# A change to a kernel

A Trainium2 kernel in raw Bass. Each change is traced through the code before it is run; then its result is given, and at the end why.

## The inputs

From the reference program:

~~~python
D_MODEL = 1024
BATCH = 1
SEQ = 512
DEPTH = 1
POOL_WINDOWS = (2, 4, 8, 16)
POOL_GROUPS = len(POOL_WINDOWS)
POOL_GROUP_W = 128
POOL_W = POOL_GROUPS * POOL_GROUP_W
N_HEADS = 8
HEAD_DIM = 64
N_KV_GROUPS = 2
HEADS_PER_GROUP = N_HEADS // N_KV_GROUPS
ATTN_W = N_HEADS * HEAD_DIM
KV_W = N_KV_GROUPS * HEAD_DIM
N_KV_SLOTS = 6
N_NSA_BRANCHES = 3
CMP_BLOCK = 32
CMP_STRIDE = 16
CMP_HIDDEN = 128
SEL_BLOCK = 64
N_SELECT = 16
WINDOW = 512
QUERY_CHUNK = 16
ROPE_THETA = 500000.0
ROT_DIM = HEAD_DIM // 4
N_MERGE = 2
D_FF = 2816
CONV_WIDTH = 3
IN_W = POOL_W + ATTN_W + N_KV_SLOTS * KV_W + N_HEADS * N_NSA_BRANCHES + N_MERGE * D_MODEL
RMS_EPS = 1e-6
NEG_INF = -1e30
SEL_FORCE = 1e9
CHUNK = 64
EPS = 1e-6
GDN_HEADS = 4
GDN_DK = 128
GDN_DV = 128
GDN_CONV = 4
ATT_HEADS = 8
ATT_DH = 64
ATT_BAND = 9
REL_CLIP = 128
FFN_CONV = 3
KEY_A = GDN_HEADS * GDN_DK
VAL_A = GDN_HEADS * GDN_DV
WIDTH_B = ATT_HEADS * ATT_DH
D_IN = sum(IN_SIZES)
CONV_A = 2 * KEY_A + VAL_A
def setup_inputs(seed=0):
    out = dict(first_inputs(seed))
    for name, value in second_inputs(seed + 1).items():
        if name != "x":
            out[name + "_2"] = value
    return out
def setup_inputs(seed=0):
    import zlib
    import numpy as np
    out = dict(_drawn_inputs(seed))
    spreads = {}
    factors = {'q_norm_g': 8.0,
     'k_norm_g': 8.0,
     'cmp_pe': 3.353,
     'conv_b': 8.0,
     'norm_mix_w_2': 6.161,
     'gdn_norm_w_2': 8.0,
     'norm_ffn_w_2': 15.711,
     'conv_ffn_b_2': 16.729,
     'norm_final_w_2': 7.487,
     'rel_bias_2': 4.087}
    for name, (base, spread) in spreads.items():
        noise = np.random.default_rng([zlib.crc32(name.encode()), seed]).standard_normal(out[name].shape)
        drawn = base * np.exp(spread * noise) if base else spread * noise
        out[name] = jnp.asarray(drawn.astype(out[name].dtype))
    for name, factor in factors.items():
        out[name] = (out[name] * factor).astype(out[name].dtype)
    return out
~~~

## The kernel

This version passes the check below. Parts that the changes do not touch are left out, as marked.

~~~python
from contextlib import ExitStack
import numpy as np
import concourse.bass as bass
from concourse import mybir
F32 = mybir.dt.float32
F32R = mybir.dt.float32r
I32 = mybir.dt.int32
ALU = mybir.AluOpType
ACT = mybir.ActivationFunctionType
AXX = mybir.AxisListType.X
P = 128
T = 512
D = 1024
DK = D // P
FF = 2816
FK = FF // P
NT = T // P
NH = 8
DH = 64
GH = 4
CH = 64
NCH = T // CH
NCMP = (T - 32) // 16 + 1
NEG = -1.0e30
EPS = 1e-6
CMP_PIECES = 8
SLOT = 11 * P
STAGES = [
# ... lines 29 to 32 left out
PIECES = 4
def fill_plan(steps):
    plan, total = {}, 0
    for name, n, num, den in steps:
        start = total
        for i in range(n):
            behind = start + num * (i + 1) // den
            plan[name, i] = (total, behind)
            total = behind
    return plan, total
# ... lines 43 to 49 left out
CONST = {}
# ... lines 51 to 56 left out
N_CONST = _at
PARAM = {}
# ... lines 59 to 64 left out
N_PARAM = _at
# ... lines 66 to 69 left out
    def put(name, value):
        at, n = CONST[name]
        c[:, at:at + n] = value
# ... lines 73 to 76 left out
    for half in (0, DH):
# ... lines 78 to 94 left out
    tok = (np.arange(NT)[None, :, None] * P + np.arange(P)[:, None, None])
# ... lines 96 to 102 left out
    for half in (0, DH):
# ... lines 104 to 107 left out
def lin(a, b, i):
    return a + b * i if isinstance(i, int) else i * b + a
class Chunk:
    def __init__(self, first, half, i, index, loop):
        self.first, self.half, self.i, self.index, self.loop = first, half, i, index, loop
        self.slot = first % 2
    def count(self, more=0):
        return lin(self.first + more, 2 * self.half, self.i)
    def loads(self):
        return lin(16 * (self.first // 2 + 1), 16 * self.half, self.i)
def units(eng, n):
    full = n // 2
    for j in range(2):
        yield 0, j
    if full > 2:
        with eng.Fori(1, full - 1) as i:
            for j in range(2):
                yield i, j
    for u in range(2 * (full - 1), n):
        yield u // 2, u % 2
def chunk_table():
    base, at, sizes = {}, 0, []
    for name, n, per, kt in STAGES:
        base[name] = at
        sizes += [kt] * (n * per)
        at += n * per
    return base, sizes
def two_blocks(nc, t_in, out):
    BASE, SIZES = chunk_table()
    INFO = {name: (n, per, kt) for name, n, per, kt in STAGES}
    NCHUNK = len(SIZES)
    def chunk(name, i, j, q=0):
        n, per, kt = INFO[name]
        local = per * j + q
        return Chunk(BASE[name] + local, per, i, lin(local, 2 * per, i), not isinstance(i, int))
    ctx = ExitStack()
    with ctx:
        kb = 1024
        base = -(-nc.sbuf_base // 512) * 512
        def sb(name, shape, dt, at):
            return nc.alloc_sbuf_tensor_at(name, shape, dt, offset=base + int(at))
        def sem(name):
            return ctx.enter_context(nc.semaphore(name))
        at = 0
# ... lines 152 to 154 left out
        X = sb("X", [P, DK, T], F32, at); at += DK * T * 4
# ... lines 156 to 164 left out
        def area(name, shape, dt, at_kb):
            n = 4 * int(np.prod(shape[1:]))
            assert at_kb * kb + n <= arena_size, (name, at_kb, n, arena_size)
            return sb(name, shape, dt, arena + at_kb * kb)
        def const(name, *shape):
            a, n = CONST[name]
            v = consts[:, a:a + n]
            if len(shape) == 2:
                v = v.rearrange("p (a b) -> p a b", a=shape[0])
            return v
        def param(name, a=0, n=None):
            at, size = PARAM[name]
            return params[:, at + a:at + a + (size - a if n is None else n)]
        gains = param("gain").rearrange("p (a b) -> p a b", b=1)
        ident, ones, halves = const("ident"), const("ones"), const("halves")
# ... lines 180 to 186 left out
        KC, VC, VS, VW, KS, KW, GT = range(8, 15)
# ... lines 188 to 225 left out
        p2a = area("p2a", [P, 17, T], F32, 0)
# ... lines 227 to 233 left out
        p_t = area("p_t", [P, GH, NT, P], F32, 58)
# ... lines 235 to 240 left out
        state = area("state", [P, 2, GH, P], F32, 88)
        u_new = area("u_new", [P, 2, GH, P], F32, 92)
# ... lines 243 to 255 left out
        w_t, uv = x_inv, a_t
        o_nat = p2a[:, 4:8, :].rearrange("p c (h d) -> p c h d", h=GH)
        o_sq = p2a[:, 8:12, :].rearrange("p c (h d) -> p c h d", h=GH)
        oa = area("oa", [P, 2, T], F32, 34)
# ... lines 260 to 274 left out
        banks = ctx.enter_context(nc.psum_tensor("banks", [P, 8, T], F32))
        ACC, BS, BT, BO = 0, 2, 4, 6
        POOLED = (BS + 1, BT + 1)
        def bank(n, shape=None):
            v = banks[:, n, :]
            return v.rearrange("p (a b) -> p a b", a=shape) if shape else v
        late1 = nc.dram_tensor("late1_scratch", (DK, 2, P, T), F32, kind="Internal").ap()
        late2 = nc.dram_tensor("late2_scratch", (6 + DK, 2, P, T), F32, kind="Internal").ap()
        rel_dram = nc.dram_tensor("rel_scratch", (NH, 640), F32, kind="Internal").ap()
# ... lines 284 to 334 left out
        class Attention:
            def __init__(self, b, pairs, per_tile, sm, p, pt, cols, o_hi, o_lo):
                self.pairs, self.per_tile = pairs, per_tile
                self.sm, self.p, self.pt, self.o_hi, self.o_lo = sm, p, pt, o_hi, o_lo
# ... lines 339 to 357 left out
        r_w, r_cp, r_ws, r_u, r_ds, r_s, r_o, r_ocp = (
            sem("r_" + x) for x in ("w", "cp", "ws", "u", "ds", "s", "o", "ocp"))
        f_dve, f_act, f_pe = sem("f_dve"), sem("f_act"), sem("f_pe")
        oa_h, oa_l = sem("oa_h"), sem("oa_l")
        LATE_BANK = (1, 1)
        block = ctx.enter_context(nc.Block())
        WITH_X = 4 * GH
        def corrected(k):
            return 2 * min(k + 1, WITH_X) + max(k + 1 - WITH_X, 0)
        def level(n):
            return const("level", 6, P)[:, n, :].unsqueeze(1).to_broadcast([P, NT, P])
        POOL_STEPS = [5 + gi for gi in range(4)]
        def pooling(eng, gi):
            step = [sum(POOL_STEPS[:gi])]
            def then(ins):
                step[0] += 1
                ins.then_inc(pooled, 1)
                eng.wait_ge(pooled, step[0])
            w, cur, u, d = 2 ** (gi + 1), 0, p1[:, gi, :], 1
            then(eng.tensor_copy(pool_pad[:, 0, 16:], u))
            while d < w:
                then(eng.tensor_tensor(pool_pad[:, 1 - cur, 16:], pool_pad[:, cur, 16:],
                                       pool_pad[:, cur, 16 - d:16 + T - d], ALU.add))
                cur, d = 1 - cur, 2 * d
            s, m = pool_pad[:, cur, :], pool_pad[:, 1 - cur, :]
            then(eng.tensor_scalar(m[:, 32:], s[:, 32:], 1.0 / w, None, ALU.mult))
            then(eng.tensor_tensor(m[:, 16:32], s[:, 16:32], const("count", 4, 16)[:, gi, :], ALU.mult))
            then(eng.tensor_tensor(u, m[:, 16:], u, ALU.subtract))
        def rows(half):
            return slice(half * DH, (half + 1) * DH)
        def ahead(c, q_kt):
            if c.loop:
                return Chunk(c.first + 2, c.half, c.i, None, True), q_kt
            n = c.count() + 2
            return (Chunk(n, 0, 0, None, False), SIZES[n]) if n < NCHUNK else (None, 0)
        def low(eng, c, kt):
            eng.wait_ge(hi_ready, c.count(1))
            eng.tensor_tensor(w_lo[:, c.slot, 0:kt * P], w_raw[:, c.slot, 0:kt * P],
                              w_hi[:, c.slot, 0:kt * P], ALU.subtract).then_inc(lo_ready, 1)
        def next_low(eng, name, i, j, q=0):
            c2, kt2 = ahead(chunk(name, i, j, q), INFO[name][2])
            if c2:
                low(eng, c2, kt2)
        def wait(eng, s, value):
            if not isinstance(value, int) or value > 0:
                eng.wait_ge(s, value)
        @block.sync
        def _(sp):
            def cmp_piece(e):
                sp.dma_start(cmp_w1.rearrange("p c (e n) -> p (c e) n", e=CMP_PIECES // 2)[:, e, :],
                             t_in["cmp_w1"][e]).then_inc(cmp_in, 16)
            def load(c, name, kt):
                wait(sp, lo_ready, c.count(-1))
                sp.dma_start(w_raw[:, c.slot, 0:kt * P], t_in["w_" + name][c.index]).then_inc(w_loaded[c.slot], 16)
            def store_late(b, late, stage, n):
                sp.wait_ge(filled[b], n + 1)
                sp.dma_start(late[n // 2, n % 2], stage[:, n % 2, :]).then_inc(late_stored[b][n % 2], 16)
            def late(name, b, scratch, stage):
                n = INFO[name][0]
                for c in range(n):
                    load(chunk(name, c // 2, c % 2), name, DK)
                    if c >= 3:
                        store_late(b, scratch, stage, c - 3)
            def merge(name, b, last, late_, scratch, stage, first_gate, sg):
                n = INFO[late_][0]
                def gates(m, j):
                    sp.dma_start(sg[:, j, :, :], scratch.rearrange("n a p t -> n p a t")[m + first_gate])\
                        .then_inc(gate_in[b][j], 16)
# ... lines 426 to 478 left out
            def lows(name, plan, total):
                state = [0]
                def serve(*at):
                    upto = (plan[at][0] if at else total) // PIECES
                    while state[0] < upto:
                        next_low(pool, name, state[0] // 2, state[0] % 2)
                        state[0] += 1
                return serve
# ... lines 487 to 540 left out
        def _(act):
            def high(c, kt):
                act.wait_ge(w_loaded[c.slot], c.loads())
                wait(act, chunk_done, c.count(-1))
                act.activation(w_hi[:, c.slot, 0:kt * P], w_raw[:, c.slot, 0:kt * P], ACT.Copy)\
                    .then_inc(hi_ready, 1)
            def next_high(name, i, j, q=0):
                c2, kt2 = ahead(chunk(name, i, j, q), INFO[name][2])
                if c2:
                    high(c2, kt2)
            def plain(name, behind_pair=None):
                for i, j in units(act, INFO[name][0]):
                    next_high(name, i, j)
                    if behind_pair and isinstance(i, int) and i == 0 and j == 1:
                        behind_pair()
            def late(name, plan, total):
                state = [0]
                def serve(*at):
                    upto = (plan[at][0] if at else total) // PIECES
                    while state[0] < upto:
                        next_high(name, state[0] // 2, state[0] % 2)
                        state[0] += 1
                return serve
            def logs_and_exps():
                act.preload_act_table_set("natural_log_exp_and_others")
            def norm(n):
                logs_and_exps()
                act.wait_ge(mean_done, n + 1)
                act.activation(rms_inv[:, :], bank(BS), ACT.Ln, bias=EPS, scale=1.0 / D).then_inc(ln_done, 1)
                act.wait_ge(ln_done, n + 1)
                act.activation(rms_inv[:, :], rms_inv[:, :], ACT.Exp, scale=-0.5).then_inc(inv_done, 1)
            def gained(n, m, j):
                if n < 4:
                    act.activation(h_hi[:, m, :], X[:, m, :], ACT.Copy, scale=gains[:, m + DK * n, :])\
                        .then_inc(hh_done, 1)
                wait(act, sum_done, m + (DK * n - 1))
                act.activation(sq_ring[:, j, :], X[:, m, :], ACT.Square).then_inc(sq_done, 1)
            def residual(name, n):
                for m in range(DK):
                    i, j = m // 2, m % 2
                    for q in range(INFO[name][1]):
                        next_high(name, i, j, q)
                    act.wait_ge(x_done, lin(DK * (n - 1) + j + 1, 2, i))
                    gained(n, lin(j, 2, i), j)
            def merge(name, b, sg, mt, mix_hi):
                for i, j in units(act, DK):
                    m = lin(j, 2, i)
                    act.wait_ge(gate_in[b][j], lin(16, 16, i))
                    act.activation(sg[:, j, :, :], sg[:, j, :, :], ACT.Sigmoid).then_inc(gate_sig[b], 1)
                    next_high(name, i, j)
                    act.wait_ge(mixed[b], lin(j + 1, 2, i))
                    act.activation(mix_hi[:, m, :], mt[:, 2, :], ACT.Copy).then_inc(mix_hh[b], 1)
            def ffn(name, b, steps):
                for i, j in units(act, FK):
                    next_high(name, i, j, 0)
                    act.wait_ge(conv_done[b], lin(steps * j + 4, 2 * steps, i))
                    act.activation(t_gate[:, j, :], t_gate[:, j, :], ACT.Silu).then_inc(silu_done[b], 1)
                    next_high(name, i, j, 1)
                    act.wait_ge(gated[b], lin(j + 1, 2, i))
                    act.activation(act_hi[:, lin(j, 2, i), :], t_gate[:, j, :], ACT.Copy).then_inc(act_hh[b], 1)
            def inverse_roots(tiles, sq, rt, s_sq, s_ms, s_ln, s_inv, s_used, scale, serve=None):
                def square(n):
                    wait(act, s_ms, n - 1)
                    act.activation(sq[:, n % 2, :], tiles[n], ACT.Square).then_inc(s_sq, 1)
# ... lines 605 to 645 left out
            def fetch(n, first):
                act.dma_start(p2b[:, first:first + 4, :].rearrange("p (n a) t -> p n a t", a=2),
                              late2[first // 2:first // 2 + 2].rearrange("n a p t -> p n a t"))\
                    .then_inc(qkv_in[n], 16)
# ... lines 650 to 659 left out
            def tables():
                act.wait_ge(start_step, 9)
                act.activation(rope[:, 1, :], angle[:, 1, :], ACT.Sin).then_inc(sin_done, 1)
                act.activation(rope[:, 0, :], angle[:, 2, :], ACT.Sin).then_inc(sin_done, 1)
                act.wait_ge(start_step, 11)
                act.dma_start(rel_dram, rel_ext[:, :]).then_inc(rel_stored, 16)
                act.dma_start(cmp_w2[:, :, :], t_in["cmp_w2"]).then_inc(cmp_in, 16)
                act.dma_start(pool_w[:, :, :], t_in["pool_w"]).then_inc(cmp_in, 16)
# ... lines 668 to 674 left out
            for v in range(2):
                serve("turn", v)
                act.wait_ge(turned[0], v + 1)
                act.activation(v1_nat[:, v, :, :], bank(BO + v, NT), ACT.Copy).then_inc(v_copied[0], 1)
            act.wait_ge(turned[0], 3)
            act.activation(gate_t[:, :, :], banks[:, BT, 0:NT * 24].rearrange("p (a b) -> p a b", a=NT),
                           ACT.Copy).then_inc(v_copied[0], 1)
            serve("turn", 2)
            for c in range(2):
                act.wait_ge(c_pe, c + 1)
                act.activation(hid[:, c, :], banks[0:2 * NCMP, BS + c, 0:P], ACT.Silu).then_inc(c_act, 1)
            serve("compress", 0)
            for c in range(2):
                act.wait_ge(c_pe, c + 3)
                act.activation(hid_t[:, c, :], banks[:, BT + c, 0:2 * NCMP], ACT.Copy).then_inc(c_act, 1)
            serve("compress", 1)
            act.wait_ge(c_pe, 5)
            act.activation(kc_tmp[:, 0, :], banks[:, BO, 0:NCMP], ACT.Square).then_inc(c_act, 1)
            act.wait_ge(c_pe, 6)
            act.wait_ge(pad_zero, 3)
            act.activation(vc_nat[0:NCMP, :, :], banks[0:NCMP, BO + 1, 0:2 * DH].rearrange("p (a b) -> p a b", a=2),
                           ACT.Copy).then_inc(c_act, 1)
            serve("compress", 2)
            logs_and_exps()
# ... lines 699 to 714 left out
            for r in range(8):
                act.wait_ge(s_pe, 3 + r)
                act.activation(pc_t[0:NCMP, 4 * r:4 * r + 4, :], banks[0:NCMP, BT + r % 2, :].rearrange(
                    "p (a b) -> p a b", a=4), ACT.Copy).then_inc(s_act, 1)
            attention(att1, serve)
            serve()
# ... lines 721 to 726 left out
            for i, j in units(act, 12):
                next_high("in2c", i, j)
                act.wait_ge(cv_done, lin(5 * j + 5, 10, i))
                act.activation(p2a[:, lin(j, 2, i), :], cv[:, j, :], ACT.Silu).then_inc(cv_silu, 1)
            plain("in2z")
            serve = late("fill2", FILL2, FILLED2)
# ... lines 733 to 740 left out
            act.wait_ge(blk_zero, 3)
            act.activation(gb_rows[0:GH, :], p2a[0:GH, 16, :], ACT.Sigmoid).then_inc(g_act, 1)
            logs_and_exps()
            serve("gates", 0)
            act.wait_ge(g_pe, 1)
            act.activation(gd_cols[:, :, :], banks[:, BO, 0:NT * 64].rearrange("p (a b) -> p a b", a=NT),
                           ACT.Copy).then_inc(g_act, 1)
            act.wait_ge(g_act, 5)
            act.activation(gd_bg[:, :, :], gd_cols[:, :, 32:32 + GH], ACT.Exp).then_inc(g_act, 1)
            serve("gates", 1)
            act.wait_ge(g_dve, 7)
            for h in range(GH):
                act.wait_ge(d_pe, 6 * h + 1)
                wait(act, d_dve, 11 * (h - 1) + 5 if h else 0)
                wait(act, d_act, 7 * h)
                act.activation(gam_row[:, :], bank(BS), ACT.Exp).then_inc(d_act, 1)
                act.wait_ge(d_dve, 11 * h + 1)
                for p in range(NT):
                    act.activation(dec[:, p, :], dec[:, p, :], ACT.Exp, bias=gd_neg[:, p, h:h + 1])\
                        .then_inc(d_act, 1)
                act.wait_ge(d_dve, 11 * h + 3)
                act.activation(gd_kd[:, h, :], gd_kd[:, h, :], ACT.Exp).then_inc(d_act, 1)
                act.wait_ge(d_act, 7 * h + 1)
                act.activation(gd_last[:, h, :], gam_row[:, CH - 1:T:CH], ACT.Copy).then_inc(d_act, 1)
                serve("rows", h)
            serve("ready", 0)
            for h in range(GH):
                serve("first", h)
            for k in range(5 * GH):
                act.wait_ge(i_bx, GH + k + 1)
                wait(act, i_pe, corrected(k - 2) if k >= 2 else 0)
                act.activation(bx[:, k % 2, :, :], bank(BT + k % 2, NT), ACT.Copy).then_inc(i_cp, 1)
                serve("level", k)
            for h in range(GH):
                act.wait_ge(r_w, 2 * h + 1)
                act.activation(w_t[:, h, :, :], bank(BT + h % 2, NT), ACT.Copy).then_inc(r_cp, 1)
                act.wait_ge(r_w, 2 * h + 2)
                act.activation(uv[:, h, :, :], bank(BO + h % 2, NT), ACT.Copy).then_inc(r_cp, 1)
            act.activation(p2a[:, 12:16, :], p2a[:, 12:16, :], ACT.Silu).then_inc(f_act, 1)
            logs_and_exps()
            for p in range(NT):
                serve("chunk", 2 * p)
                serve("chunk", 2 * p + 1)
                act.wait_ge(r_o, 2 * p + 2)
                act.activation(o_nat[:, p, :, :], bank(BO + p % 2, GH), ACT.Copy).then_inc(r_ocp, 1)
            act.wait_ge(r_ocp, NT)
            act.activation(o_sq, o_nat, ACT.Square).then_inc(f_act, 1)
            serve("out", 0)
            act.wait_ge(late_stored[1][0], 16 * 6)
            act.wait_ge(late_stored[1][1], 16 * 6)
            fetch("q", 0)
            act.wait_ge(f_dve, 1)
            fetch("v", 8)
            act.activation(o_red[:, :], o_red[:, :], ACT.Ln, bias=EPS, scale=1.0 / P).then_inc(f_act, 1)
            act.wait_ge(f_act, 3)
            act.activation(o_red[:, :], o_red[:, :], ACT.Exp, scale=-0.5).then_inc(f_act, 1)
            serve("out", 1)
            for h in range(GH):
                act.wait_ge(f_dve, 3 + h)
                act.activation(oa_hi[:, h, :], oa[:, h % 2, :], ACT.Copy).then_inc(oa_h, 1)
                if h == 1:
                    serve("out", 2)
            fetch("k", 4)
            act.wait_ge(rel_stored, 16)
            act.wait_ge(oa_l, GH)
            act.dma_start(rel[:, :, :], diagonals(rel_dram)).then_inc(rel_loaded, 16)
            serve("out", 3)
            for v in range(4):
                serve("turn", v)
                act.wait_ge(turned[1], v + 1)
                act.activation(v2_nat[:, :, v * P:(v + 1) * P], bank(BO + v % 2, NT), ACT.Copy)\
                    .then_inc(v_copied[1], 1)
            attention(att2, serve)
            serve()
            merge("mix2", 1, sg2, mt2, mix2_hi)
            residual("out2", 3)
            norm(3)
            ffn("up2", 1, 8)
            residual("down2", 4)
            norm(4)
        @block.vector
        def _(dve):
            def sub(out_, a, b):
                return dve.tensor_tensor(out_, a, b, ALU.subtract)
            def gained(n, m, j, first):
                if n < 4:
                    dve.wait_ge(hh_done, m + (DK * n + 1))
                    dve.scalar_tensor_tensor(h_lo[:, m, :], X[:, m, :], gains[:, m + DK * n, :], h_hi[:, m, :],
                                             ALU.mult, ALU.subtract).then_inc(hl_done, 1)
                dve.wait_ge(sq_done, m + (DK * n + 1))
                if first:
                    dve.tensor_copy(sq_sum[:, :], sq_ring[:, j, :]).then_inc(sum_done, 1)
                else:
                    dve.wait_ge(sum_done, m + DK * n)
                    dve.tensor_tensor(sq_sum[:, :], sq_sum[:, :], sq_ring[:, j, :], ALU.add).then_inc(sum_done, 1)
            def scaled(dst, src):
                return dve.tensor_tensor(dst, src, rms_inv[:, :], ALU.mult)
            def late(name, b, plan, total, stage):
                state = [0]
                def serve(*at):
                    upto = (plan[at][0] if at else total) // PIECES
                    while state[0] < upto:
                        n = state[0]
                        dve.wait_ge(chunk_done, chunk(name, n // 2, n % 2).count(1))
                        wait(dve, late_stored[b][n % 2], 16 * (n // 2))
                        scaled(stage[:, n % 2, :], bank(ACC + (n + LATE_BANK[b]) % 2)).then_inc(filled[b], 1)
                        state[0] += 1
                return serve
            def residual(name, n):
                per = INFO[name][1]
                for i, j in units(dve, DK):
                    m = lin(j, 2, i)
                    for q in range(per - 1):
                        next_low(dve, name, i, j, q)
                    dve.wait_ge(chunk_done, chunk(name, i, j, per - 1).count(1))
                    dve.tensor_tensor(X[:, m, :], X[:, m, :], bank(ACC + j), ALU.add).then_inc(x_done, 1)
                    gained(n, m, j, isinstance(i, int) and m == 0)
                    next_low(dve, name, i, j, per - 1)
            def copy_tiles(name, dst, lows=False):
                for i, j in units(dve, INFO[name][0]):
                    dve.wait_ge(chunk_done, chunk(name, i, j).count(1))
                    scaled(dst[:, lin(j, 2, i), :], bank(ACC + j)).then_inc(copied[name], 1)
                    if lows:
                        next_low(dve, name, i, j)
            def merge(name, b, sg, mt, mix_hi, mix_lo):
                dve.wait_ge(lo_ready, BASE[name] + 2)
                for i, j in units(dve, DK):
# ... lines 868 to 870 left out
                    wait(dve, mixed[b], m)
                    dve.tensor_tensor(mt[:, 0, :], bank(BS), sg[:, j, 0, :], ALU.mult).then_inc(y_pool_done[b], 1)
                    dve.wait_ge(chunk_done, chunk(name, i, j).count(1))
                    dve.tensor_tensor(mt[:, 1, :], bank(BS + 1), sg[:, j, 1, :], ALU.mult).then_inc(y_nsa_done[b], 1)
                    dve.wait_ge(y_pool_done[b], lin(j + 1, 2, i))
                    dve.wait_ge(y_nsa_done[b], lin(j + 1, 2, i))
# ... lines 877 to 881 left out
            def ffn(name, b, steps):
                prm = param("conv1" if b == 0 else "conv2").rearrange("p (f w) -> p f w", w=4)
                def conv(dst, src, raw, f, done, i, j):
                    def w(k):
                        return prm[:, f, k:k + 1]
# ... lines 887 to 889 left out
                    wait(dve, act_hl[b], lin(j - 1, 2, i))
                    dve.tensor_scalar(dst, raw, w(2), w(3), ALU.mult, ALU.add).then_inc(conv_done[b], 1)
                    dve.wait_ge(conv_done[b], lin(done + 2, 2 * steps, i))
                    dve.scalar_tensor_tensor(dst[:, 1:], raw[:, 0:T - 1], w(1), dst[:, 1:], ALU.mult, ALU.add)\
# ... lines 894 to 897 left out
                for i, j in units(dve, FK):
                    f = lin(j, 2, i)
                    val = t_val[:, j, :]
                    dve.wait_ge(chunk_done, chunk(name, i, j, 0).count(1))
                    conv(t_gate[:, j, :], bank(ACC), t_raw[:, 0, :], f, steps * j, i, j)
                    next_low(dve, name, i, j, 0)
                    dve.wait_ge(chunk_done, chunk(name, i, j, 1).count(1))
                    if b == 0:
                        wait(dve, gated[b], lin(j - 1, 2, i))
# ... lines 907 to 958 left out
            def start(ins):
                step[0] += 1
                ins.then_inc(start_step, 1)
                dve.wait_ge(start_step, step[0])
# ... lines 963 to 965 left out
            TURN = (6.28125, 0.0019350051879882812, 3.019915981956753e-07)
            MAGIC = 12582912.0
# ... lines 968 to 988 left out
            def rotate(n):
                x = p1[:, tiles[n][0], :]
                dve.wait_ge(n_gain, n + 1)
                wait(dve, n_sum, n - 1)
                dve.tensor_tensor(nr_c[:, n % 2, :], x, rope[:, 0, :], ALU.mult).then_inc(n_cos, 1)
                dve.wait_ge(n_rot, n + 1)
                dve.tensor_tensor(nr_s[:, n % 2, :], bank(BT + n % 2), rope[:, 1, :], ALU.mult).then_inc(n_sin, 1)
                dve.wait_ge(n_cos, n + 1)
                dve.wait_ge(n_sin, n + 1)
                dve.tensor_tensor(x, nr_c[:, n % 2, :], nr_s[:, n % 2, :], ALU.add).then_inc(n_sum, 1)
# ... lines 999 to 1085 left out
            for i, j in units(dve, 12):
                t = lin(j, 2, i)
                src, raw, dst = bank(ACC + j), cv_raw[:, j, :], cv[:, j, :]
                dve.wait_ge(chunk_done, chunk("in2c", i, j).count(1))
                wait(dve, cv_done, lin(5 * j - 5, 10, i))
                scaled(raw, src).then_inc(cv_done, 1)
                dve.wait_ge(cv_done, lin(5 * j + 1, 10, i))
                wait(dve, cv_silu, lin(j - 1, 2, i))
                dve.tensor_scalar(dst, raw, taps[:, t, 3:4], None, ALU.mult).then_inc(cv_done, 1)
                for k in range(1, 4):
                    dve.wait_ge(cv_done, lin(5 * j + k + 1, 10, i))
# ... lines 1097 to 1102 left out
            dve.wait_ge(copied["in2z"], 5)
            dve.tensor_scalar(gz[g, :], p2a[g, 16, :], col["dt_bias"], None, ALU.add).then_inc(g_dve, 1)
            dve.wait_ge(g_dve, 1)
            dve.scalar_tensor_tensor(gz2[g, :], gz[g, :], -1.0, gz[g, :], ALU.mult, ALU.max).then_inc(g_dve, 1)
# ... lines 1107 to 1128 left out
            def every(mask):
                return mask.unsqueeze(1).to_broadcast(sq3)
            def per_token(c_):
                return c_.unsqueeze(2).to_broadcast(sq3)
            dve.wait_ge(l_out, 8)
            for h in range(GH):
# ... lines 1135 to 1137 left out
                wait(dve, d_dve, b)
                dve.tensor_tensor(dec[:, :, :], bank(BS, NT), every(const("decay")), ALU.add).then_inc(d_dve, 1)
                for half in range(2):
                    e = CH - 1 if half == 0 else P - 1
                    sub(gd_kd[rows(half), h, :], banks[rows(half), BS, e:T:P],
                        gd_cols[rows(half), :, 32 + h]).then_inc(d_dve, 1)
                dve.wait_ge(d_pe, 6 * h + 2)
                dve.tensor_tensor(beta_strict[:, :, :], bank(BS + 1, NT), every(const("strict")), ALU.mult)\
# ... lines 1146 to 1148 left out
                dve.wait_ge(d_act, 7 * h + 1)
                dve.tensor_tensor(p2a[:, h, :], p2a[:, h, :], gam_row[:, :], ALU.mult).then_inc(d_dve, 1)
                dve.wait_ge(d_act, 7 * h + 5)
                dve.tensor_tensor(p_t[:, h, :, :], bank(BT + 1, NT), dec[:, :, :], ALU.mult).then_inc(d_dve, 1)
                dve.wait_ge(d_dve, b + 6)
                dve.tensor_tensor(dec[:, :, :], bank(BT, NT), dec[:, :, :], ALU.mult).then_inc(d_dve, 1)
                dve.wait_ge(d_dve, b + 7)
                dve.tensor_tensor(a_t[:, h, :, :], dec[:, :, :], beta_strict[:, :, :], ALU.mult).then_inc(d_dve, 1)
# ... lines 1157 to 1167 left out
            for h in range(GH):
                dve.wait_ge(i_mask, h + 1)
                sub(y_inv[:, h, :, :], every(ident), b_t[:, (h + 2) % GH, :, :]).then_inc(i_y, 1)
                dve.wait_ge(i_bx, h + 1)
                sub(x_inv[:, h, :, :], every(ident), bank(BT + h % 2, NT)).then_inc(i_x, 1)
                serve("first", h)
            def update(k):
                h = k % GH
                if k < WITH_X:
                    dve.wait_ge(i_pe, corrected(k) - 1)
                    sub(x_inv[:, h, :, :], x_inv[:, h, :, :], bank(BS + k % 2, NT)).then_inc(i_x, 1)
                dve.wait_ge(i_pe, corrected(k))
                sub(y_inv[:, h, :, :], y_inv[:, h, :, :], bank(BO + k % 2, NT)).then_inc(i_y, 1)
            for k in range(5 * GH):
                serve("level", k)
                update(k)
            for c in range(NCH):
                p, half, slot = c // 2, c % 2, c // 2 % 2
                rs = rows(half)
                if c == 0:
                    dve.wait_ge(r_cp, 2 * GH)
                    dve.tensor_copy(u_new[rs, slot, :, :], uv[rs, :, p, :]).then_inc(r_u, 1)
                else:
                    dve.wait_ge(r_ws, c)
                    sub(u_new[rs, slot, :, :], uv[rs, :, p, :], bank(BS + c % 2, GH)[rs]).then_inc(r_u, 1)
                if c == NCH - 1:
                    serve("chunk", c)
                    break
                dve.wait_ge(r_ds, c + 1)
                wait(dve, r_o, c)
                wait(dve, r_s, GH * c)
                for h in range(GH):
                    new = bank(BT + c % 2, GH)[:, h, :]
                    if c == 0:
                        dve.tensor_copy(state[:, 0, h, :], new).then_inc(r_s, 1)
                    else:
                        dve.scalar_tensor_tensor(state[:, c % 2, h, :], state[:, (c - 1) % 2, h, :],
                                                 gd_last[:, h, c:c + 1], new, ALU.mult, ALU.add).then_inc(r_s, 1)
                serve("chunk", c)
            dve.wait_ge(f_act, 2)
            dve.tensor_reduce(o_red[:, :], o_sq.rearrange("p c h d -> p (c h) d"), AXX, ALU.add).then_inc(f_dve, 1)
            dve.wait_ge(f_act, 4)
            on = o_nat.rearrange("p c h d -> p (c h) d")
            dve.tensor_tensor(on, on, o_red[:, :].unsqueeze(2).to_broadcast([P, NT * GH, P]), ALU.mult)\
                .then_inc(f_dve, 1)
            serve("out", 0)
            serve("out", 1)
            for h in range(GH):
                dve.wait_ge(f_pe, h + 1)
                wait(dve, oa_l, h - 1)
                dve.scalar_tensor_tensor(oa[:, h % 2, :], bank(BT + h % 2), param("gdn_gain"), p2a[:, 12 + h, :],
                                         ALU.mult, ALU.mult).then_inc(f_dve, 1)
                dve.wait_ge(oa_h, h + 1)
                sub(oa_lo[:, h, :], oa[:, h % 2, :], oa_hi[:, h, :]).then_inc(oa_l, 1)
                if h == 1:
                    serve("out", 2)
            serve("out", 3)
            for v in range(4):
                serve("turn", v)
            dve.wait_ge(blk_zero, 4)
            attention(att2, lambda j, half, w: rel[:, 2 * j + half, w - 1::-1], serve)
            merge("mix2", 1, sg2, mt2, mix2_hi, mix2_lo)
            residual("out2", 3)
            dve.wait_ge(inv_done, 4)
            ffn("up2", 1, 8)
            residual("down2", 4)
            dve.wait_ge(inv_done, 5)
            for m in range(DK):
                dve.scalar_tensor_tensor(y_out[:, m, :], X[:, m, :], gains[:, 4 * DK + m, :], rms_inv[:, :],
                                         ALU.mult, ALU.mult).then_inc(y_done, 1)
        @block.tensor
        def _(pe):
            def product(c, dst, hi, lo, ks, first, last, done, ready=None):
                for n, (ks_, kr) in enumerate(ks):
                    w_h = w_hi[:, c.slot, ks_ * P:(ks_ + 1) * P]
                    w_l = w_lo[:, c.slot, ks_ * P:(ks_ + 1) * P]
                    if ready:
                        pe.wait_ge(ready[0], ready[1] + kr + 1)
                    pe.matmul(dst, w_h, hi[:, kr, :], start=first and n == 0, stop=False)
                    pe.matmul(dst, w_h, lo[:, kr, :], start=False, stop=False)
                    mm = pe.matmul(dst, w_l, hi[:, kr, :], start=False, stop=last and n == len(ks) - 1)
                if done:
                    mm.then_inc(done, 1)
            def late(name, b, plan, total, before):
                state = [0]
                def fill(*at):
                    upto = plan[at][1] if at else total
                    while state[0] < upto:
                        n, r = state[0] // PIECES, state[0] % PIECES
                        c = chunk(name, n // 2, n % 2)
                        if r == 0:
                            pe.wait_ge(lo_ready, c.count(1))
                            if n < 2:
                                pe.wait_ge(before[0], before[1] - 1 + n)
                            wait(pe, filled[b], n - 1)
                        ks = [(k, k) for k in range(2 * r, 2 * r + 2)]
                        product(c, bank(ACC + (n + LATE_BANK[b]) % 2), h_hi, h_lo, ks, r == 0, r == PIECES - 1,
                                chunk_done if r == PIECES - 1 else None)
                        state[0] += 1
                return fill
            def whole(n, off=0):
                return [(k, off + k) for k in range(n)]
            def norm(n):
                if n == 0:
                    pe.wait_ge(consts_in, 16)
                pe.wait_ge(sum_done, DK * (n + 1))
                pe.matmul(bank(BS), ones, sq_sum[:, :], start=True, stop=True).then_inc(mean_done, 1)
            def linear(name, n, used, per=1, mean=True):
                for i, j in units(pe, INFO[name][0]):
                    c = chunk(name, i, j)
                    pe.wait_ge(lo_ready, c.count(1))
                    wait(pe, used, lin(per * (j - 2) + 1, 2 * per, i))
                    first = isinstance(i, int) and i == 0 and j == 0
                    if first and mean and n:
                        pe.wait_ge(x_done, DK * n - 1)
                    product(c, bank(ACC + j), h_hi, h_lo, whole(DK), True, True, chunk_done,
                            (hl_done, DK * n) if first and mean else None)
                    if first and mean:
                        norm(n)
            def residual(name, n, hi, lo, split_):
                nchunk, kt = INFO[name][1], INFO[name][2]
                for i, j in units(pe, DK):
                    wait(pe, x_done, lin(DK * (n - 1) + j - 1, 2, i) if not (isinstance(i, int) and i == 0) else 0)
                    for q in range(nchunk):
                        c = chunk(name, i, j, q)
                        pe.wait_ge(lo_ready, c.count(1))
                        first = isinstance(i, int) and i == 0 and j == 0
                        product(c, bank(ACC + j), hi, lo, whole(kt, kt * q), q == 0, q == nchunk - 1, chunk_done,
                                (split_, 0) if first else None)
            def merge(name, b, y1, y2, nlate):
                for i, j in units(pe, DK):
                    m = lin(j, 2, i)
                    c = chunk(name, i, j)
                    pe.wait_ge(lo_ready, c.count(1))
                    wait(pe, y_pool_done[b], m)
                    product(c, bank(BS), *y1, [(k, k) for k in range(4)], True, True, first_half[b])
                    wait(pe, y_nsa_done[b], m)
                    product(c, bank(BS + 1), *y2, [(4 + k, k) for k in range(4)], True, True, chunk_done)
                pe.wait_ge(filled[b], nlate)
            def ffn(name, b, n, steps):
# ... lines 1308 to 1322 left out
                pe.wait_ge(conv_done[b], steps * (FK - 1) + 5)
            def turn(dst, src, n=P, last=None):
                return pe.transpose(dst, src, ident[0:n, 0:n])
            def attention(a, q_tile, k_tile, v_tile, first_values=None, fill=None):
# ... lines 1327 to 1367 left out
            def rotate(n):
                pe.wait_ge(n_gain, n + 1)
                wait(pe, n_sin, n - 1)
                pe.matmul(bank(BT + n % 2), const("rot"), p1[:, tiles[n], :], start=True, stop=True)\
                    .then_inc(n_rot, 1)
# ... lines 1373 to 1470 left out
            for n in range(8):
                pe.wait_ge(l_sq, n + 1)
                wait(pe, l_ln, n - 1)
                pe.matmul(bank(BS + n % 2), ones, l2_sq[:, n % 2, :], start=True, stop=True).then_inc(l_ms, 1)
                fill("norm", n)
            fill("gates", 0)
# ... lines 1477 to 1485 left out
            for h in range(GH):
                q_, k_, v_ = p2a[:, h, :], p2a[:, GH + h, :], p2a[:, 2 * GH + h, :]
                b = 11 * (h - 1)
                def free(n):
                    if h:
                        pe.wait_ge(d_dve, b + n)
                free(3)
                if h:
                    pe.wait_ge(d_act, 7 * (h - 1) + 1)
                pe.matmul(bank(BS), pick[0:64, GH + h, :], gb_rows[:, :], start=True, stop=True).then_inc(d_pe, 1)
                free(4)
                pe.matmul(bank(BS + 1), pick[0:64, h, :], gb_rows[:, :], start=True, stop=True).then_inc(d_pe, 1)
                fill("rows", h)
                for n, (dst, lhs, rhs) in enumerate(((BT, k_, k_), (BT + 1, k_, q_), (BO, k_, None), (BO + 1, v_, None))):
# ... lines 1500 to 1540 left out
                mm.then_inc(i_bx, 1)
                fill("level", k)
                if k:
                    corrections(k - 1)
            corrections(5 * GH - 1)
            pe.wait_ge(i_y, 6 * GH)
            pe.wait_ge(i_x, 5 * GH)
            for h in range(GH):
                for m, dst in ((0, BT), (1, BO)):
                    wait(pe, r_cp, 2 * (h - 2) + 1 + m)
                    for p in range(NT):
                        lhs, rhs = (k_bg[:, h, p, :], y_inv[:, h, p, :]) if m == 0 else \
                            (y_inv[:, h, p, :], v_b[:, h, p, :])
                        mm = pe.matmul(banks[:, dst + h % 2, p * P:(p + 1) * P], lhs, rhs, start=True, stop=True)
                    mm.then_inc(r_w, 1)
            pe.wait_ge(r_cp, 2 * GH)
            for c in range(NCH):
                p, half, slot = c // 2, c % 2, c // 2 % 2
                rs, tok = rows(half), slice(c * CH, (c + 1) * CH)
                if c:
                    pe.wait_ge(r_s, GH * c)
                    for h in range(GH):
                        w = w_t[:, h, :, :].rearrange("p a b -> p (a b)")
                        mm = pe.matmul(banks[rs, BS + c % 2, h * P:(h + 1) * P], w[:, tok],
                                       state[:, (c - 1) % 2, h, :], start=True, stop=True)
                    mm.then_inc(r_ws, 1)
                fill("chunk", c)
                pe.wait_ge(r_u, c + 1)
                if c < NCH - 1:
                    for h in range(GH):
                        mm = pe.matmul(banks[:, BT + c % 2, h * P:(h + 1) * P], k_dec[rs, h, p, :],
                                       u_new[rs, slot, h, :], start=True, stop=True)
                    mm.then_inc(r_ds, 1)
                if half == 0:
                    wait(pe, r_ocp, p - 1)
                for h in range(GH):
                    dst = banks[rs, BO + p % 2, h * P:(h + 1) * P]
                    if c:
                        pe.matmul(dst, p2a[:, h, tok], state[:, (c - 1) % 2, h, :], start=True, stop=False)
                    mm = pe.matmul(dst, p_t[rs, h, p, rs], u_new[rs, slot, h, :], start=c == 0, stop=True)
                mm.then_inc(r_o, 1)
            fill("out", 0)
            fill("out", 1)
            pe.wait_ge(f_dve, 2)
            for h in range(GH):
                wait(pe, f_dve, h + 1 if h >= 2 else 0)
                for p in range(NT):
                    mm = turn(banks[:, BT + h % 2, p * P:(p + 1) * P], o_nat[:, p, h, :])
                mm.then_inc(f_pe, 1)
            fill("out", 2)
            fill("out", 3)
            for v in range(4):
                fill("turn", v)
                pe.wait_ge(qkv_in["v"], 16)
                wait(pe, v_copied[1], v - 1)
                for k in range(NT):
                    mm = turn(banks[:, BO + v % 2, k * P:(k + 1) * P], p2b[:, 8 + v, k * P:(k + 1) * P])
                mm.then_inc(turned[1], 1)
            pe.wait_ge(v_copied[1], 4)
            pe.wait_ge(qkv_in["q"], 16)
            pe.wait_ge(qkv_in["k"], 16)
            attention(att2, lambda j: p2b[:, j, :], lambda j, b: p2b[:, 4 + j, :],
                      lambda j, b, half, k: v2_nat[:, k, j * P + half * DH:j * P + (half + 1) * DH], fill=fill)
            pe.wait_ge(att2.low, 4)
            pe.wait_ge(oa_l, 4)
            merge("mix2", 1, (oa_hi, oa_lo), (ob_hi, ob_lo), INFO["fill2"][0])
            residual("out2", 3, mix2_hi, mix2_lo, mix_hl[1])
            ffn("up2", 1, 3, 8)
            residual("down2", 4, act_hi, act_lo, act_hl[1])
            norm(4)
def diagonals(rows_dram):
    view = rows_dram[0:NH, 0:T]
    return bass.AP(tensor=view.tensor, offset=view.offset, ap=[[1, P], [640, NH], [1, T]])
def by_tiles(w, columns=None):
    k, m = w.shape
    if columns is None:
        t = w.reshape(k // P, P, m // P, P)
    else:
        t = np.zeros((k, len(columns), P), w.dtype)
        for n, cols in enumerate(columns):
            for at, a, b in cols:
                t[:, n, at:at + b - a] = w[:, a:b]
        t = t.reshape(k // P, P, len(columns), P)
    return np.ascontiguousarray(t.transpose(2, 1, 0, 3)).reshape(t.shape[2], P, -1)
def by_columns(v):
    return v.reshape(-1, P).T
def kernel(**inputs):
# ... lines 1628 to 1631 left out
    def straight(first, n):
        return [[(0, first + P * t, first + P * (t + 1))] for t in range(n)]
    def gate_pairs(first):
        return [[(0, at, at + P)] for m in range(DK) for at in (first + P * m, first + D + P * m)]
# ... lines 1636 to 1642 left out
    def gate_and_value(w):
        t = by_tiles(w)
        return np.stack([t[:FK], t[FK:]], 1).reshape(2 * FK, P, -1)
    def in_halves(w):
        t = by_tiles(w)
        return np.ascontiguousarray(t.reshape(DK, P, 2, -1).transpose(0, 2, 1, 3)).reshape(2 * DK, P, -1)
# ... lines 1649 to 1673 left out
    prm = np.zeros((P, N_PARAM), np.float32)
    def put(name, value, rows_=slice(0, P)):
        at, n = PARAM[name]
        prm[rows_, at:at + n] = value
# ... lines 1678 to 1685 left out
    def taps(w, b=None):
        rows_ = [by_columns(x) for x in w] + ([by_columns(b)] if b is not None else [])
        return np.stack(rows_, 2).reshape(P, -1)
# ... lines 1689 to 1696 left out
    t_in = {name: nc.dram_tensor("in_" + name, v.shape, mybir.dt.from_np(v.dtype), kind="ExternalInput").ap()
            for name, v in feeds.items()}
    out = nc.dram_tensor("out_t", (P, DK, T), F32, kind="ExternalOutput").ap()
# ... lines 1700 to 1704 left out
~~~

## The check

Each version is built for the chip and then run in the instruction-level simulator with its race detector on. The run must end, and the outputs must be finite and agree with the reference within bounds. A version can fail by a data race, a semaphore race, a deadlock, NaN or inf, wrong values, a read of memory that it has not written, or a refusal by the build. The simulator fills memory that was never written with NaN and refuses most reads of bytes that still belong to an earlier tile.

## Change 1, to the kernel above

~~~diff
--- before.py
+++ after.py
@@ -385,6 +385,8 @@
             then(eng.tensor_tensor(u, m[:, 16:], u, ALU.subtract))
         def rows(half):
             return slice(half * DH, (half + 1) * DH)
+        def across(c):
+            return rows(1 - c % 2)
         def ahead(c, q_kt):
             if c.loop:
                 return Chunk(c.first + 2, c.half, c.i, None, True), q_kt
@@ -778,12 +780,12 @@
                 act.activation(uv[:, h, :, :], bank(BO + h % 2, NT), ACT.Copy).then_inc(r_cp, 1)
             act.activation(p2a[:, 12:16, :], p2a[:, 12:16, :], ACT.Silu).then_inc(f_act, 1)
             logs_and_exps()
-            for p in range(NT):
-                serve("chunk", 2 * p)
-                serve("chunk", 2 * p + 1)
-                act.wait_ge(r_o, 2 * p + 2)
-                act.activation(o_nat[:, p, :, :], bank(BO + p % 2, GH), ACT.Copy).then_inc(r_ocp, 1)
-            act.wait_ge(r_ocp, NT)
+            for c in range(NCH):
+                serve("chunk", c)
+                act.wait_ge(r_o, c + 1)
+                act.activation(o_nat[across(c), c // 2, :, :], bank(BS + c % 2, GH)[across(c)], ACT.Copy)\
+                    .then_inc(r_ocp, 1)
+            act.wait_ge(r_ocp, NCH)
             act.activation(o_sq, o_nat, ACT.Square).then_inc(f_act, 1)
             serve("out", 0)
             act.wait_ge(late_stored[1][0], 16 * 6)
@@ -1194,7 +1196,6 @@
                     serve("chunk", c)
                     break
                 dve.wait_ge(r_ds, c + 1)
-                wait(dve, r_o, c)
                 wait(dve, r_s, GH * c)
                 for h in range(GH):
                     new = bank(BT + c % 2, GH)[:, h, :]
@@ -1559,10 +1560,13 @@
                 rs, tok = rows(half), slice(c * CH, (c + 1) * CH)
                 if c:
                     pe.wait_ge(r_s, GH * c)
+                    wait(pe, r_ocp, c - 1)
                     for h in range(GH):
-                        w = w_t[:, h, :, :].rearrange("p a b -> p (a b)")
-                        mm = pe.matmul(banks[rs, BS + c % 2, h * P:(h + 1) * P], w[:, tok],
-                                       state[:, (c - 1) % 2, h, :], start=True, stop=True)
+                        w, cols = w_t[:, h, :, :].rearrange("p a b -> p (a b)"), slice(h * P, (h + 1) * P)
+                        pe.matmul(banks[rs, BS + c % 2, cols], w[:, tok], state[:, (c - 1) % 2, h, :],
+                                  start=True, stop=True)
+                        mm = pe.matmul(banks[across(c), BS + c % 2, cols], p2a[:, h, tok], state[:, (c - 1) % 2, h, :],
+                                       start=h == 0, stop=False, skip_group_check=True)
                     mm.then_inc(r_ws, 1)
                 fill("chunk", c)
                 pe.wait_ge(r_u, c + 1)
@@ -1571,21 +1575,19 @@
                         mm = pe.matmul(banks[:, BT + c % 2, h * P:(h + 1) * P], k_dec[rs, h, p, :],
                                        u_new[rs, slot, h, :], start=True, stop=True)
                     mm.then_inc(r_ds, 1)
-                if half == 0:
-                    wait(pe, r_ocp, p - 1)
                 for h in range(GH):
-                    dst = banks[rs, BO + p % 2, h * P:(h + 1) * P]
-                    if c:
-                        pe.matmul(dst, p2a[:, h, tok], state[:, (c - 1) % 2, h, :], start=True, stop=False)
-                    mm = pe.matmul(dst, p_t[rs, h, p, rs], u_new[rs, slot, h, :], start=c == 0, stop=True)
+                    mm = pe.matmul(banks[across(c), BS + c % 2, h * P:(h + 1) * P], p_t[rs, h, p, rs],
+                                   u_new[rs, slot, h, :], start=c == 0 and h == 0, stop=True,
+                                   skip_group_check=True)
                 mm.then_inc(r_o, 1)
             fill("out", 0)
             fill("out", 1)
             pe.wait_ge(f_dve, 2)
             for h in range(GH):
                 wait(pe, f_dve, h + 1 if h >= 2 else 0)
-                for p in range(NT):
-                    mm = turn(banks[:, BT + h % 2, p * P:(p + 1) * P], o_nat[:, p, h, :])
+                for c in range(NCH):
+                    rs = across(c)
+                    mm = pe.transpose(banks[:, BT + h % 2, c * CH:(c + 1) * CH], o_nat[rs, c // 2, h, :], ident[rs, rs])
                 mm.then_inc(f_pe, 1)
             fill("out", 2)
             fill("out", 3)
~~~

### Trace

1. The diff, hunk by hunk.
   - A helper `across(c)` returns the other 64 partitions.
   - ACT: eight copies replace four, from `bank(BS + c % 2)` to `o_nat[across(c), c // 2]`; `r_ocp` now ends at 8.
   - DVE: `wait(dve, r_o, c)` is removed.
   - PE: the query product moves ahead of `r_ws`, into bank 2 + c%2 on the other half, behind a new `r_ocp` wait of c-1.
   - PE: the `p_t` product follows into the same place, and the BO wait is removed.
   - PE: the transposes become eight 64-row ones per head, into bank BT + h%2.

2. Names and shapes. `across` sits beside `rows`, so every engine body can see it. For c=0 it is 64:128, for c=1 0:64, for c=7 0:64. The ACT copy has [64, 4, 128] on both sides with equal start partitions, PSUM to SBUF, which is legal.

3. Do the written bits survive the sharing?
   - At c=2 bank 2 holds `w_t` times state on partitions 0-63, with `start=True` for each head. It holds the query product on 64-127, with `start` only at h=0.
   - The Trainium skill's PSUM page says a start clears the whole bank, but only on the quadrants written. The `w_t` starts therefore clear quadrants 0 and 1, and the query start clears 2 and 3.
   - Heads 1 to 3 then find clear bits and overwrite. `p_t` with `start=False` finds set bits and adds.
   - At c=0 only `start=c == 0 and h == 0` clears, and heads 1 to 3 overwrite.
   - At c=7 bank 3 has `w_t` on 64-127 and the output on 0-63, the same pattern. Fill products go to banks 0 and 1. The values come out right.
   - The new products carry `skip_group_check=True`. The `w_t` products do not, but each opens and closes its group on its own quadrants.

4. Is bank 2 or 3 still in use when chunk 0 or 1 begins? Both were used by the corrections. PE waits for `i_y` 24 and `i_x` 20 (4+20 and 4+16), so DVE has finished its reads.

5. Can PE overwrite an uncopied output? At c=2 the wait is `r_ocp` 1, so chunk 0 is copied. At c=5 it is 4, so chunk 3 is copied; it shares bank 3. At c=7 it is 6, covering chunk 5. At c=1 there is no earlier output in bank 3. The reuse is ordered.

6. Could ACT and DVE meet in one bank? DVE at chunk c reads bank 2 + c%2 after `r_ws`, which follows the ACT copy of chunk c-2. The copy of c-1 is in the other bank. The copy of c waits for `r_o` c+1, and PE reaches that only after `r_u` c+1. No overlap exists.

7. What did the removed `wait(dve, r_o, c)` guard?
   - DVE at c writes `state[:, c % 2]`, last read by PE in chunk c-1. Both PE reads now sit before the `r_ws` increment of that chunk, and DVE has passed `r_ws` c.
   - For c=2, `state[:, 0]` was read in chunk 1 (`r_ws` 1), while DVE has waited for 2. For c=6, chunk 5's reads are behind `r_ws` 6.
   - `u_new` at c=4 reuses slot 0, read by chunk 0. `r_ws` 4 is raised by a later matmul, and the skill states that MATMULs complete in program order. Each hazard remains covered.

8. Deadlock? PE at c needs ACT's copy of c-2, which needs `r_o` c-1, already raised by then. ACT's `serve("chunk", c)` waits for pieces finished before step c. At odd c the relation of serve to `r_o` is as in the printed original. At even c the copy now precedes the next serve, but PE's step c calls for weights prepared two chunks ahead. The plan's rates are left out; even and odd steps share one rate within a named step, so no cycle shows.

9. `o_nat` reuse and ordering. It occupies `p2a[:, 4:8]`, whose key reads precede the recurrence. Square, reduction and scaling are per partition, so swapping the halves is harmless. ACT waits for `r_ocp` 8 before squaring, and `f_act` and `f_dve` keep their counts. BO now has its last readers behind `r_cp` 8, which PE waited for. The ACT fetches still come after `r_o` 8.

10. Transpose values. For c=0 the input is `o_nat[64:128, 0, h, :]` with `ident[64:128, 64:128]`, giving [128, 64] in columns 0:64. For c=1 the input is partitions 0-63, giving columns 64:128. For c=7 the columns are 448:512. Token order is restored and both operands start on one partition.

11. Are the eight transposes safe against one another?
    - c=0 contracts 64 rows at partition 64, and c=1 contracts 64 rows at partition 0. These are two different row tiles of the 64-row mode.
    - Both write all 128 partitions of bank BT + h%2. For h=0 this is bank 4, all four quadrants, eight writes in a row alternating between row tiles, with no wait between them.
    - Does queue order suffice? The skill says different row tiles run concurrently and must not access one PSUM bank at once, and that software has to order them. It reports a measured `PSUM_COLLISION` for two row tiles into one bank and quadrant, disjoint columns being no excuse for accesses to the same bank. Completing in program order does not stop the overlap in time.
    - The old `turn` used all 128 partitions, hence a single row tile. This hazard is new.

12. Does it occur elsewhere? In the recurrence `w_t` and the query product both use 128 rows and differ only in column tile, which the skill allows. `k_dec` and `p_t` of one chunk share the row tile `rs`, and those of the next chunk go to the other bank after waits. Only the transposes offend.

13. Weighing. Synchronization, written bits and the halves' mapping all hold as traced. The one fault found is the unordered pair of row-tile writes into bank 4 or 5, present at each head. It would show as a PSUM bank conflict if the check models concurrent row tiles; if PE accesses count as ordered by the queue alone, the version would pass with right values. The forecast is the bank conflict, held with moderate confidence.

Verdict before the run: it fails with a data race (chance of passing: 45 in 100).

### Result

The version failed with a data race.

~~~text
PsumBankConflict: PSUM bank conflict (core 0): PE WRITE(banks) and the earlier PE WRITE(banks) both use PSUM bank 4, partitions 0-31, and nothing orders them: the earlier instruction is PE instruction #4592 and engine PE is only synchronized with PE instructions through #4555. PSUM collision: two Tensor Engine matmuls from different row tiles (stationary operands at SBUF partitions 64 and 0, tiling mode 64x128) write the same PSUM bank quadrant (partitions 0-127 and 0-127) without ordering. The PE array runs different row tiles of one tiling mode concurrently; on trn2 this is NRT error 1004 (PSUM_COLLISION) at 4 or more fp32 columns per matmul and silently wrong sums at 1-2 columns.
Prior Instruction I-9746 :  PE Matmult wait:S[f_dve]>=2 out=[dt.float32@banks_set+2048:[[4096, 128], [1, 64]]] in=[dt.float32@consts_56_set+241600:[[3774, 64], [1, 64]], dt.float32@p2a_105_set+559104:[[8704, 64], [1, 128]]] start_tensor_calc=True stop_tensor_calc=True is_transpose=True tile_size=(64, 128) tile_position=(64, 0) 
Current Instruction I-9747 :  PE Matmult out=[dt.float32@banks_set+2112:[[4096, 128], [1, 64]]] in=[dt.float32@consts_56_set:[[3774, 64], [1, 64]], dt.float32@p2a_105_set+2048:[[8704, 64], [1, 128]]] start_tensor_calc=True stop_tensor_calc=True is_transpose=True tile_size=(64, 128) tile_position=(0, 0) 
~~~

## Trying a fix

Step 11 found this fault. I-9746 and I-9747 are its c=0 and c=1 transposes for h=0, at row tiles (64, 0) and (0, 0), both writing bank 4. Full 128-row products with half of `ident` can supply the swap from a single row tile.

~~~diff
--- before.py
+++ after.py
@@ -1588,5 +1588,6 @@
                 for c in range(NCH):
                     rs = across(c)
-                    mm = pe.transpose(banks[:, BT + h % 2, c * CH:(c + 1) * CH], o_nat[rs, c // 2, h, :], ident[rs, rs])
+                    mm = pe.matmul(banks[:, BT + h % 2, c * CH:(c + 1) * CH], o_nat[:, c // 2, h, :], ident[:, rs],
+                                   start=True, stop=True)
                 mm.then_inc(f_pe, 1)
             fill("out", 2)
~~~

Every product now contracts all 128 partitions, so no two row tiles meet in bank 4 or 5. Columns 64:128 of `ident` pick the even chunk and columns 0:64 the odd one, restoring token order. Each start clears only written bits, the column ranges are disjoint, and `f_pe` keeps its count. The added risks are fp32 product rounding in place of a transpose and a later fault that the stopped run hid; both seem small. Chance of passing: 90 in 100.

The patched version passed the check.

The run confirms that the eight full-height products per head pass with values within bounds, and that the stopped run hid no further fault that the check reports; the patched version was not run on a chip. The patch cures the fault and adds no wait. It gives up only the 64-row contraction and the transpose mode in that one line. The printed code shows no other place to mend.

## Why change 1 failed

The deciding rule is in the message and on the Trainium skill's PSUM page: different row tiles of one tiling mode run concurrently, so queue order does not order their writes to one bank and quadrant. Before the change, `turn` on all 128 rows kept these lines to a single row tile.

A chip would be harmed: the skill measured error 1004 for such writes at 4 or more fp32 columns, and these have 64. This kernel on a chip: not run.

The trace in hindsight. The forecast was right, and by the real cause. Step 11 decided it. The result settles the doubt left in step 13, whether queue order alone would count for two PE writes; it does not across row tiles of one tiling mode. The patched version keeps the moved query products, the `r_ocp` waits and the removed `r_o` wait, so steps 3 to 7 agree with a simulator pass. Step 8 rested on left-out plan rates, and step 9's claim on the key reads on left-out lines.

To carry over. When a full-height transpose or matmul is split into pieces that contract 64 or 32 partitions, compare the start partitions of the pieces' operands. Pieces from different row tiles of one tiling mode must not write the same PSUM bank and quadrant without a wait or an explicit drain between them, even in disjoint columns.
